# A change to a kernel

A Trainium2 kernel in raw Bass. Each change is traced through the code before it is run; then its result is given, and at the end why.

## The inputs

From the reference program:

~~~python
D_MODEL = 2048
BATCH = 1
SEQ = 512
DEPTH = 1
CTX_LEN = 256
GRID_W = 64
N_DIR = 2
D_MIX = D_MODEL
SSD_WIDTH = D_MIX // 2
GDN_WIDTH = D_MIX - SSD_WIDTH
SSD_HEAD_DIM = 64
SSD_HEADS = SSD_WIDTH // SSD_HEAD_DIM
SSD_GROUPS = 2
SSD_HEADS_PER_GROUP = SSD_HEADS // SSD_GROUPS
SSD_STATE = 128
SSD_CONV_DIM = SSD_WIDTH + 2 * SSD_GROUPS * SSD_STATE
GDN_HEAD_DIM = 128
GDN_HEADS = GDN_WIDTH // GDN_HEAD_DIM
GDN_CONV_DIM = 3 * GDN_WIDTH
CONV_K = 5
CHUNK = 128
EPS = 1e-6
OFF_XBC = D_MIX
OFF_DT = OFF_XBC + SSD_CONV_DIM
OFF_QKV = OFF_DT + N_DIR * SSD_HEADS
OFF_BETA = OFF_QKV + GDN_CONV_DIM
OFF_ALPHA = OFF_BETA + N_DIR * GDN_HEADS
IN_DIM = OFF_ALPHA + N_DIR * GDN_HEADS
DEPTH_2 = 2
PLE_DIM = 256
N_EVEN = (DEPTH_2 + 1) // 2
N_ODD = DEPTH_2 // 2
CHUNK_2 = 64
CONV_W = 4
A_DK = 128
A_WIDTH = D_MODEL // 2
A_HEADS = A_WIDTH // A_DK
A_DV = A_WIDTH // A_HEADS
A_QK = A_HEADS * A_DK
B_WIDTH = D_MODEL // 2
B_BLOCK = 128
B_BLOCKS = B_WIDTH // B_BLOCK
LRU_C = 8.0
def setup_inputs(seed=0):
    out = dict(first_inputs(seed))
    for name, value in second_inputs(seed + 1).items():
        if name != "x":
            out[name + "_2"] = value
    return out
def setup_inputs(seed=0):
    import zlib
    import numpy as np
    out = dict(_drawn_inputs(seed))
    spreads = {}
    factors = {'ctx': 3.457,
     'c_ctx': 4.806,
     'b_ada': 4.068,
     'post_norm_w': 3.183,
     'conv_ssd_b': 6.318,
     'ssd_d': 4.496,
     'ssd_norm_w': 3.596,
     'gdn_norm_w': 6.105,
     'e_norm_2': 4.794,
     'a_lb_logits_2': 8.0,
     'a_norm_2': 8.0,
     'b_conv_b_2': 3.45,
     'b_b_r_2': 8.0,
     'b_b_i_2': 5.551,
     'o_norm_2': 6.565,
     'c_conv_b_2': 200.0,
     'c_b_i_2': 64.0,
     'c_norm_2': 30.631,
     'ple_norm_2': 39.088,
     'final_norm_2': 20.534}
    for name, (base, spread) in spreads.items():
        noise = np.random.default_rng([zlib.crc32(name.encode()), seed]).standard_normal(out[name].shape)
        drawn = base * np.exp(spread * noise) if base else spread * noise
        out[name] = jnp.asarray(drawn.astype(out[name].dtype))
    for name, factor in factors.items():
        out[name] = (out[name] * factor).astype(out[name].dtype)
    return out
~~~

## The kernel

This version passes the check below. Parts that the changes do not touch are left out, as marked.

~~~python
from contextlib import ExitStack
import numpy as np
import concourse.bass as bass
from concourse import mybir
F32 = mybir.dt.float32
F32R = mybir.dt.float32r
ALU = mybir.AluOpType
ACT = mybir.ActivationFunctionType
AX = mybir.AxisListType
EXP_LN = "natural_log_exp_and_others"
P = 128
D = 2048
KD = D // P
LAT = 512
CTX = 256
# ... lines 16 to 18 left out
CHUNKS = TOK // P
CTX_CHUNKS = CTX // P
# ... lines 21 to 25 left out
        before = nc.snapshot_sems()
# ... lines 27 to 35 left out
    def __init__(self, sem, per=1, base=0):
        self.sem, self.per, self.base = sem, per, base
    def value(self, it, n):
        return it * self.per + (self.base + n)
def constants():
# ... lines 41 to 45 left out
    for lev in range(LEVELS):
        b = 1 << lev
        blk, half = r // (2 * b), (r // b) % 2
        low.append((blk[:, None] == blk[None, :]) & (half[:, None] == 1) & (half[None, :] == 0))
# ... lines 50 to 65 left out
GDN_H = 8
GDN_TABS = 5
PAIRS = GDN_H // 2
LC = CHUNKS - CTX_CHUNKS
# ... lines 70 to 77 left out
def gdn_stage(nc, consts, kq, kq_in, qkvT, tabs, cum_rows, gnorm, zT, yT, blocks_in, blocks_out, w_mix, y_ready, mix_part, kq_tile):
    ORDER = [list(range(CHUNKS)), [1, 0, 5, 4, 3, 2]]
    ident, ones, neg = consts["ident"], consts["ones"], consts["neg"]
    with ExitStack() as ctx:
        def sb(name, *shape):
            return ctx.enter_context(nc.sbuf_tensor("gdn_" + name, [P, *shape], F32))
        def sem(name):
            return nc.alloc_semaphore("gdn_" + name)
        q_n, k_n = [kq[i][:, 0:LAT] for i in range(2)], [kq[i][:, LAT:LAT + TOK] for i in range(2)]
        bank = [ctx.enter_context(nc.psum_tensor(f"gdn_bank{i}", [P, 512], F32)) for i in range(8)]
        with ExitStack() as late:
            def late_tile(name, *shape):
                return late.enter_context(nc.sbuf_tensor("mt_" + name, [P, *shape], F32R))
# ... lines 91 to 102 left out
        a_t, attn = [sb(f"a_t{i}", CHUNKS, 2, P) for i in range(4)], [sb(f"attn{i}", LC, 2, P) for i in range(4)]
        qdec = [sb(f"qdec{i}", LC, 2, P) for i in range(2)]
        v_tok, k_tok = [sb(f"v_tok{i}", CHUNKS, P) for i in range(4)], [sb(f"k_tok{i}", CHUNKS, P) for i in range(4)]
        y_by_d, x_by_d = [sb("y_m0", 2, 2, CHUNKS, P)], sb("x_m", 2, 2, CHUNKS, B64)
        blk, tri, part = sb("blk", B32, B32), sb("tri", B32, B32), sb("part", 16 * 16)
        ncum = sb("ncum", CHUNKS, 2, GDN_H)
        eps, ln_scale = sb("eps", 1), sb("ln_scale", 1)
        with ExitStack() as early:
            def split(part):
                return early.enter_context(nc.sbuf_tensor(f"mx_y_{part}", [P, MIX, LAT], F32R))
            y_hi, y_lo = split("hi"), split("lo")
            mix = Projection(nc, early, "mx", (y_hi, y_lo),
                             [Job("plain", w_mix, P * n, mix_part[n], stores=True, kd=MIX) for n in range(MIX_JOBS)],
                             4, None, acc=[[bank[0]], [bank[1]]], ahead=4)
            mix.buffers(nc, early, "mx")
# ... lines 118 to 128 stand in the diff
        squared, sums, norm_ln, inv_norm, normed = sem("squared"), sem("sums"), sem("norm_ln"), sem("inv_norm"), sem("normed")
        v_turned, v_copied, k_turned, k_copied = sem("v_turned"), sem("v_copied"), sem("k_turned"), sem("k_copied")
        dec_arg, dec_set, qdec_exp, q_decayed = sem("dec_arg"), sem("dec_set"), sem("qdec_exp"), sem("q_decayed")
        kq_ready, kk_ready, attn_set, a_set, a_turned_set = sem("kq_ready"), sem("kk_ready"), sem("attn_set"), sem("a_set"), sem("a_turned_set")
        gathered, blk_in, tri_init, part_set, tri_step = sem("gathered"), sem("blk_in"), sem("tri_init"), sem("part_set"), sem("tri_step")
# ... lines 134 to 140 stand in the diff
        S_STEPS = 2 * (CHUNKS - 1)
        O_STEPS = 2 * LC
        TRI_STEPS = B32 - 1
# ... lines 144 to 159 left out
        def _(sp):
            def load_kq(hd):
                if hd >= 2:
                    sp.wait_ge(kk_ready, 2 * (hd - 1))
# ... lines 164 to 170 left out
            def load_arg(hd):
                if hd >= 4:
                    sp.wait_ge(t6_ready, 2 * (hd // 2 - 1))
                sp.dma_start(a_t[hd % 4][:].rearrange("p c d q -> p (c d q)"), cum_rows[hd:hd + 1, :].to_broadcast([P, CHUNKS * 2 * P])
                             ).then_inc(arg_in[hd % 4], 16)
            def load_qdec(hd):
                if hd >= 4:
                    sp.wait_ge(o_ready, O_STEPS * (hd // 2 - 1))
                sp.dma_start(qdec[hd % 4][:].rearrange("p c d q -> p (c d q)"),
                             cum_rows[hd:hd + 1, CTX_CHUNKS * 2 * P:].to_broadcast([P, LC * 2 * P])).then_inc(qdec_in[hd % 4], 16)
            def load_z(j):
                sp.dma_start(z_in[:], zT[2 * j:2 * j + 2].rearrange("b p t -> p b t")).then_inc(z_loaded, 16)
            def gather(hd):
                j, hh = hd // 2, hd % 2
                sp.wait_ge(a_turned_set, hd + 1)
                for d in range(2):
                    dst = blocks_in[j % 2, d, hh]
                    for b in range(4):
                        rows = slice(b * B32, (b + 1) * B32)
                        src = a_t[hd % 4][rows, :, 0, rows] if d == 0 else a_turned[rows, :, rows]
# ... lines 191 to 205 left out
            def scatter_in(j):
                sp.wait_ge(tri_out, 64 * (j + 1))
                sp.wait_ge(cleared, 2 if j == 0 else 3)
                if j > 0:
                    sp.wait_ge(t6_ready, 2 * j)
                if j > 1:
                    sp.wait_ge(v_ready, STEPS * (j - 1))
# ... lines 213 to 221 left out
            mix.load_weights(sp, mix.ring)
# ... lines 223 to 233 left out
            mix.load_weights(sp, mix.chunks_at(mix_at["solved"]) + mix.ring + 2)
            scatter_out(0)
            mix.load_weights(sp, len(mix.chunks))
            scatter_in(0)
            sp.wait_ge(mix.chunk_done, len(mix.chunks))
# ... lines 239 to 242 left out
            mix.wait_stored(sp)
            for j in range(PAIRS):
# ... lines 245 to 256 left out
                if more and not ahead:
# ... lines 258 to 260 left out
                    sp.wait_ge(kk_ready, 2 * GDN_H)
# ... lines 262 to 284 left out
        def _(pe):
            def norms(p, between=None):
# ... lines 287 to 294 left out
                if p > 0:
                    pe.wait_ge(a_set, 2 * first)
                if p > 1:
                    pe.wait_ge(o_set, O_STEPS * (p - 1))
# ... lines 299 to 322 left out
            def products(hd):
# ... lines 324 to 326 left out
                for i in range(LC):
                    c = i + CTX_CHUNKS
# ... lines 329 to 331 left out
                if hd > 0:
                    pe.wait_ge(a_set, 2 * hd)
                for c in range(CHUNKS):
                    kc = k[:, c * P:(c + 1) * P]
                    last = pe.matmul(bank[6 + c // 4][:, (c % 4) * P:(c % 4 + 1) * P], kc, kc, start=True, stop=True)
                    if c in (3, 5):
                        last.then_inc(kk_ready, 1)
            def level5_t(j):
# ... lines 340 to 346 stand in the diff
                    for c in range(CHUNKS):
                        for d in range(2):
                            for pr in range(2):
                                g1, g2 = first_block(d, pr, B32)
                                at = (hh * CHUNKS + c) * B32
                                last = pe.matmul(bank[0][g2, at:at + B32], a_t[(2 * j + hh) % 4][g1, c, d, g2], x_m[g1, hh, c, d, in_block(g1)],
# ... lines 353 to 376 left out
            def level6_t(j, hh):
                pe.wait_ge(x5_set, 4 * (j + 1))
                for c in range(CHUNKS):
                    for d in range(2):
                        g1, g2 = first_block(d, 0, B64)
                        last = pe.matmul(bank[(3, 0)[hh]][g2, c * B64:(c + 1) * B64], a_t[(2 * j + hh) % 4][g1, c, d, g2], x_m[g1, hh, c, d, in_block(g1)],
# ... lines 383 to 394 left out
            def weights(j, hh):
                pe.wait_ge(k_grown, 2 * j + hh + 1)
                pe.wait_ge(y6_set, 4 * j + 2 * hh + 2)
                for b in range(3):
# ... lines 399 to 404 left out
                    if n >= 4:
                        pe.wait_ge(w_set, 6 * j + n - 3)
                    for c in range(2):
                        for d in range(2):
                            last = pe.matmul(out[:, c, d, :], w_neg[:, hh, 2 * b + c, d, :], y_m[j % 2][:, hh, 2 * b + c, d, :],
                                             start=True, stop=True)
# ... lines 411 to 417 stand in the diff
                        c = ORDER[d][n]
                        if n > 0:
                            if d == 0 and j < PAIRS - 1:
                                stay_busy(pe, bank[5], ones, 3)
                            pe.wait_ge(s_set, S_STEPS * j + 2 * n - 1 + d)
                        for hh in range(2):
                            out = bank[d][:, hh * P:(hh + 1) * P]
                            last = pe.matmul(out, y_m[j % 2][:, hh, c, d, :], v_tok[(2 * j + hh) % 4][:, c, :], start=True, stop=(n == 0))
                            if n > 0:
                                last = pe.matmul(out, w_neg[:, hh, c, d, :], state[:, (n - 1) % 2, hh, d, :], start=False, stop=True)
# ... lines 428 to 441 stand in the diff
                                out = bank[6 + d][:, hh * P:(hh + 1) * P]
                                pe.matmul(out, state[:, (n - 1) % 2, hh, d, :], qdec[(2 * j + hh) % 4][:, c - 2, d, :], start=True, stop=False)
                                last = pe.matmul(out, v_new[:, hh, d, :], attn[(2 * j + hh) % 4][:, c - 2, d, :], start=False, stop=True)
# ... lines 445 to 458 left out
            mix.pe_upto(pe, mix_at["norms"])
            norms(1, lambda: mix.pe_upto(pe, mix_at["between"]))
            mix.pe_upto(pe, mix.total)
            pe.wait_ge(mix.evacuated, MIX_JOBS)
            for j in range(PAIRS):
                more = j + 1 < PAIRS
                a, b = 2 * j + 2, 2 * j + 3
                if j in (1, 2):
                    pe.wait_ge(s_set, S_STEPS * j)
# ... lines 468 to 503 left out
            stay_busy(pe, bank[2], ones, 19)
        @block.scalar
        def _(act):
# ... lines 507 to 512 stand in the diff
                    act.wait_ge(normed, 2 * (hd - 1))
                act.activation(sq_k[hd % 2][:], k_n[hd % 2][:], ACT.Square).then_inc(squared, 1)
                act.activation(sq_q[hd % 2][:], q_n[hd % 2][:], ACT.Square).then_inc(squared, 1)
            def norms(p):
                for i, banks in enumerate(((4, 5, 6), (7, 5, 4))):
                    hd = 2 * p + i
                    for n, dst in enumerate((sq_k[i][:, 0:512], sq_k[i][:, 512:TOK], sq_q[i][:])):
                        act.wait_ge(sums, 3 * hd + n + 1)
                        act.activation(dst, bank[banks[n]][:, 0:dst.shape[1]], ACT.Ln, bias=eps[:, 0:1]).then_inc(norm_ln, 1)
# ... lines 522 to 531 left out
            def decay(hd, chunks=range(CHUNKS)):
                act.wait_ge(dec_arg, hd + 1)
                for c in chunks:
                    for d in range(2):
                        ins = act.activation(a_t[hd % 4][:, c, d, :], a_t[hd % 4][:, c, d, :], ACT.Exp, bias=ncum[:, c, d, hd:hd + 1])
# ... lines 537 to 563 left out
            def weights(j):
                for n in range(6):
                    hh, b = n // 3, n % 3
                    act.wait_ge(w_ready, 6 * j + n + 1)
                    act.activation(w_neg[:, hh, 2 * b:2 * b + 2].rearrange("p c d q -> p (c d q)"), bank[(3, 0, 1, 2)[n % 4]][:, :],
                                   ACT.Copy, scale=-1.0).then_inc(w_set, 1)
            def steps(j):
                for n in range(CHUNKS):
# ... lines 572 to 582 stand in the diff
                            act.wait_ge(o_ready, O_STEPS * j + 2 * (n - 2) + d + 1)
                            if n == 2 and d == 0 and j > 0:
                                act.wait_ge(stored, 32 * j)
# ... lines 586 to 602 left out
            def square(j):
                act.wait_ge(o_set, O_STEPS * (j + 1))
                act.activation(o_sq[:], o[:], ACT.Square).then_inc(o_squared, 1)
            def finish(j):
# ... lines 607 to 609 left out
                for hh in range(2):
                    act.wait_ge(o_sums, 2 * j + hh + 1)
                    act.activation(o_sq[:, hh, :], bank[hh][:, :], ACT.Ln, scale=1.0 / P, bias=eps[:, 0:1]).then_inc(o_ln, 1)
# ... lines 613 to 615 left out
                act.wait_ge(y_loaded, 16)
                for k in ks:
                    act.activation(y_hi[:, k, :], y_lo[:, k, :].bitcast(F32), ACT.Copy).then_inc(y_hi_set, 1)
# ... lines 619 to 624 stand in the diff
            copy(0, k_tok[0], k_turned, k_copied)
            decay(1)
            split_y(range(2, 4))
            copy(1, v_tok[1], v_turned, v_copied)
            split_y(range(4, 5))
            copy(1, k_tok[1], k_turned, k_copied)
            mix.split_high(act, 1)
            split_y(range(5, MIX))
            mix.split_high(act, mix.ring)
# ... lines 634 to 636 left out
            by_job(mix.act_upto, act, MIX)
            squares(3)
            by_job(mix.act_upto, act, mix_at["norms"])
            norms(1)
            by_job(mix.act_upto, act, mix_at["between"])
            decay(2)
            decay(3)
# ... lines 644 to 649 stand in the diff
                level5_t(j)
                if more:
                    copy(a, v_tok[a % 4], v_turned, v_copied)
                level5_y(j)
                if more:
                    copy(a, k_tok[a % 4], k_turned, k_copied)
# ... lines 656 to 659 left out
                if more:
                    copy(b, v_tok[b % 4], v_turned, v_copied)
                    copy(b, k_tok[b % 4], k_turned, k_copied)
# ... lines 663 to 679 left out
        def _(pool):
            def argument(hd):
                pool.wait_ge(arg_in[hd % 4], 16 * (hd // 4 + 1))
                pool.tensor_tensor(a_t[hd % 4][:], a_t[hd % 4][:], neg[:].unsqueeze(1).to_broadcast([P, CHUNKS, 2, P]), ALU.add).then_inc(dec_arg, 1)
            def queries(hd):
                pool.wait_ge(normed, 2 * hd + 2)
                pool.wait_ge(qdec_exp, hd + 1)
                pool.tensor_tensor(qdec[hd % 4][:], qdec[hd % 4][:], q_n[hd % 2][:].rearrange("p (c q) -> p c q", c=LC).unsqueeze(2)
                                   .to_broadcast([P, LC, 2, P]), ALU.mult).then_inc(q_decayed, 1)
# ... lines 689 to 701 left out
            for n in range(MIX_JOBS):
                mix.store(pool, n)
# ... lines 704 to 712 left out
            for n in range(len(tail.jobs)):
                tail.store(pool, n)
        @block.vector
# ... lines 716 to 724 stand in the diff
                dve.tensor_tensor(k_n[hd % 2][:], k_n[hd % 2][:], sq_k[hd % 2][:], ALU.mult).then_inc(normed, 1)
                dve.wait_ge(inv_norm, 3 * hd + 3)
                dve.wait_ge(squared, 2 * hd + 2)
                dve.tensor_tensor(q_n[hd % 2][:], q_n[hd % 2][:], sq_q[hd % 2][:], ALU.mult).then_inc(normed, 1)
            def decayed(hd):
                dve.wait_ge(dec_set, hd + 1)
                dve.wait_ge(kq_ready, hd + 1)
# ... lines 732 to 745 stand in the diff
                dve.transpose(a_turned[:], a_t[hd % 4][:, :, 1, :]).then_inc(a_turned_set, 1)
            def keys(j, t, dst, done):
                for hh in range(2):
                    hd = 2 * j + hh
                    dve.wait_ge(k_copied, 2 * (hd + 1))
                    dve.tensor_tensor(dst[:, hh], k_tok[hd % 4][:].unsqueeze(2).to_broadcast([P, CHUNKS, 2, P]),
                                       tabs[:, t, :, :, hd:hd + 1].to_broadcast([P, CHUNKS, 2, P]), ALU.mult).then_inc(done, 1)
            def triangle(j, n):
# ... lines 754 to 761 left out
                dve.tensor_tensor(outer, blk[0:TRI, 0:r, r:r + 1].to_broadcast([TRI, r, width]),
                                  tri[0:TRI, r:r + 1, r:B32].to_broadcast([TRI, r, width]), ALU.mult).then_inc(part_set, 1)
                dve.wait_ge(part_set, TRI_STEPS * j + n + 1)
                dve.tensor_tensor(tri[0:TRI, 0:r, r:B32], tri[0:TRI, 0:r, r:B32], outer, ALU.subtract).then_inc(tri_step, 1)
# ... lines 766 to 772 left out
            def steps(j, between):
                for n in range(CHUNKS):
                    for d in range(2):
                        c = ORDER[d][n]
                        between(n)
                        if n < CHUNKS - 1:
                            dve.wait_ge(s_ready, S_STEPS * j + 2 * n + d + 1)
                            if n >= 2:
                                dve.wait_ge(s_set, S_STEPS * j + 2 * n + d - 1)
                                if n >= 4:
                                    dve.wait_ge(o_ready, O_STEPS * j + 2 * (n - 4) + d + 1)
                            for hh in range(2):
                                hd = 2 * j + hh
                                s_new = bank[2 + d][:, hh * P:(hh + 1) * P]
                                if n == 0:
                                    ins = dve.tensor_copy(state[:, 0, hh, d, :], s_new)
                                else:
                                    if n == 1:
                                        dve.wait_ge(s_set, S_STEPS * j + d + 1)
                                    ins = dve.scalar_tensor_tensor(state[:, n % 2, hh, d, :], state[:, (n - 1) % 2, hh, d, :],
                                                                   tabs[:, 3, c, d, hd:hd + 1], s_new, ALU.mult, ALU.add)
                            ins.then_inc(s_set, 1)
                        between(n)
                        if n >= 4:
                            dve.wait_ge(o_ready, O_STEPS * j + 2 * (n - 2) + d + 1)
                            dve.wait_ge(o_set, O_STEPS * j + 4)
# ... lines 799 to 808 left out
            def split_y(ks):
                for k in ks:
                    dve.wait_ge(y_hi_set, k + 1)
                    dve.tensor_tensor(y_lo[:, k, :], y_lo[:, k, :].bitcast(F32), y_hi[:, k, :].bitcast(F32), ALU.subtract
                                      ).then_inc(mix.x_set, 1)
# ... lines 814 to 818 left out
            mix.split_low(dve, 1)
            split_y(range(2, MIX))
            mix.split_low(dve, mix.ring)
            for n in range(TRI_STEPS):
                triangle(0, n)
                mix.dve_upto(dve, (n + 1) * mix_at["solved"] // TRI_STEPS)
            norms(2)
            norms(3)
            mix.dve_upto(dve, mix.total)
            dve.wait_ge(mix.chunk_done, len(mix.chunks))
            dve.memset(y_by_d[1][:], 0.0).then_inc(cleared, 1)
            for j in range(PAIRS):
                more = j + 1 < PAIRS
# ... lines 832 to 845 stand in the diff
                def between(n):
                    for _ in range(2 if more and n >= 2 else 0):
                        if at[0] < TRI_STEPS:
# ... lines 849 to 854 left out
                if j == PAIRS - 2:
                    for k in range(TAIL):
                        dve.wait_ge(t_hi_set, k + 1)
                        dve.tensor_tensor(t_lo[:, k, :], t_lo[:, k, :].bitcast(F32), t_hi[:, k, :].bitcast(F32), ALU.subtract
# ... lines 859 to 863 left out
SSD_H = 16
# ... lines 865 to 870 left out
ML_H = 8
ML_CH = LAT // P
ML_E = 2
ML_TABS = 8
# ... lines 875 to 896 left out
def columns(cols, name, lo=0, n=None):
    for t, tile in enumerate(ROWS):
        at = 0
        for key, rows in tile:
            if key == name:
                return cols[:, t, at + lo:at + (rows if n is None else lo + n)]
            at += rows
    raise KeyError(name)
def opening_stage(nc, a, consts, cols, vec, x, x_inv, c_act, c_pad, u, tok, rows, sq, sum_sq, w_small, w_parts, h_dram, kept, raw, w, lead, wide01):
# ... lines 906 to 908 left out
    RING, ROWS_IN = len(w), 4
# ... lines 910 to 914 left out
    with ExitStack() as ctx:
        def sb(name, *shape, dt=F32):
            return ctx.enter_context(nc.sbuf_tensor("mod_" + name, [P, *shape], dt))
        def sem(name):
            return nc.alloc_semaphore("mod_" + name)
# ... lines 920 to 932 left out
        ident_in, others_in, rows_in, cleared = sem("ident_in"), sem("others_in"), sem("rows_in"), sem("cleared")
# ... lines 934 to 975 left out
        def _(pe):
# ... lines 977 to 1021 left out
            def project(ks):
                for k in ks:
# ... lines 1024 to 1028 left out
                    hi, lo = u[1]
# ... lines 1030 to 1083 left out
        def _(act):
# ... lines 1085 to 1102 left out
            for i in range(TILES):
                if i >= 2:
                    act.wait_ge(copied, 4 * (i - 1))
                act.dma_start(tok[:, i % 2, :], a["ctx"][0, i * P:(i + 1) * P, :] if i < CTX_CHUNKS else
                              a["x"][0, (i - CTX_CHUNKS) * P:(i - CTX_CHUNKS + 1) * P, :]).then_inc(tok_in[i % 2], 16)
                if i == 1:
                    act.wait_ge(c_loaded, 32)
                    act.wait_ge(cleared, 1)
# ... lines 1111 to 1125 left out
            act.activation(t0[:], t0[:], ACT.Ln, bias=1.0).then_inc(act_n, 1)
# ... lines 1127 to 1157 left out
        def _(pool):
# ... lines 1159 to 1161 left out
            pool.wait_ge(cleared, 2)
# ... lines 1163 to 1172 left out
        def _(dve):
            dve.memset(c_pad[:], 0.0).then_inc(cleared, 1)
            dve.memset(rows[:], 0.0).then_inc(cleared, 1)
# ... lines 1176 to 1259 left out
            dve.tensor_tensor(small_lo[:], w_small[:], small_hi[:].bitcast(F32), ALU.subtract).then_inc(small_lo_set, 1)
# ... lines 1261 to 1326 left out
class FirstWeights:
    EARLY, RING, MADE = 2, 4, 4
    def __init__(self, nc, chunk, lows):
# ... lines 1330 to 1334 left out
        self.done = nc.alloc_semaphore("first_chunk_done")
# ... lines 1336 to 1362 left out
class ZLead:
    RING = 4
    def __init__(self, nc, owner, w):
        self.source = w.rearrange("(k p) n -> p k n", p=P)
        self.chunks = list(range(self.RING))
        self.w, self.w_hi, self.w_lo = ([owner.enter_context(nc.sbuf_tensor(f"z_{nm}{r}", [P, Projection.CHUNK], dt, side="right"))
# ... lines 1369 to 1378 left out
    def split_low(self, dve):
        for r in self.chunks:
            dve.wait_ge(self.hi_set, r + 1)
            dve.tensor_tensor(self.w_lo[r][:], self.w[r][:], self.w_hi[r][:].bitcast(F32), ALU.subtract).then_inc(self.lo_set, 1)
# ... lines 1383 to 1391 left out
def project_stage(nc, name, x, segments, lat0=0, kd=KD, x_from=None, reload=None, context=None, gate=None, lead=None, kept=None,
# ... lines 1393 to 1397 left out
    R = C
# ... lines 1399 to 1402 left out
    with ExitStack() as ctx:
        def sb(nm, *shape, dt=F32):
            return ctx.enter_context(nc.sbuf_tensor(f"{name}_{nm}", [P, *shape], dt))
        def sem(nm):
            return nc.alloc_semaphore(f"{name}_{nm}")
# ... lines 1408 to 1462 left out
        def _(sp):
            def body(g, pl, it, final):
                w_v = g.w.rearrange("(k p) n -> p k n", p=P)
                for j in range(2 * C):
                    q, c = j // C, j % C
                    if g is not segments[0] or it > 0 or j > lead.order[-1]:
                        sp.wait_ge(lo_s, pl["lo"].value(it, j + 1 - R))
# ... lines 1470 to 1479 left out
        def _(pe):
            def body(g, pl, it, final):
                for j in range(2 * C):
# ... lines 1483 to 1487 left out
                    pe.wait_ge(lo_s, pl["lo"].value(it, j + 1))
# ... lines 1489 to 1493 left out
                    hi, lo = w_hi[j % R], w_lo[j % R]
# ... lines 1495 to 1592 left out
        def _(dve):
# ... lines 1594 to 1632 left out
            def body(g, pl, it, final):
                for q in range(2):
                    for c in range(C if not (final and q == 1) else 0):
# ... lines 1636 to 1640 left out
                        dve.tensor_tensor(w_lo[r][:], w[r][:], w_hi[r][:].bitcast(F32), ALU.subtract).then_inc(lo_s, 1)
# ... lines 1642 to 1691 left out
class Lead:
# ... lines 1693 to 1700 left out
        last = sorted((total - 1 - (total - 1 - r) % ring, r) for r in range(self.SLOTS))
# ... lines 1702 to 1713 left out
    def split_low(self, dve, chunks):
        for j in chunks:
            dve.wait_ge(self.hi_set, j + 1)
            dve.tensor_tensor(self.w_lo[j][:], self.w[j][:], self.w_hi[j][:].bitcast(F32), ALU.subtract).then_inc(self.lo_set, 1)
class Projection:
# ... lines 1719 to 1723 left out
        def sem(nm):
            return nc.alloc_semaphore(f"{name}_{nm}")
        def sb(nm, dt):
            return [ctx.enter_context(nc.sbuf_tensor(f"{name}_{nm}{r}", [P, self.CHUNK], dt)) for r in range(ring)]
# ... lines 1728 to 1823 left out
    def wait_stored(self, eng):
        for b in range(2):
            eng.wait_ge(self.stored[b], 16 * self.stores_in_all[b])
# ... lines 1827 to 1831 left out
    def pe_steps(self, pe, count):
        for _ in range(count):
# ... lines 1834 to 1850 left out
            hi, lo = self.w_hi[m % self.ring][:, here], self.w_lo[m % self.ring][:, here]
# ... lines 1852 to 1887 left out
    def split_low(self, eng, upto):
        while self.los < min(upto, len(self.chunks)):
            m = self.los
            eng.wait_ge(self.hi_set, m + 1)
            eng.tensor_tensor(self.w_lo[m % self.ring][:], self.w[m % self.ring][:], self.w_hi[m % self.ring][:].bitcast(F32),
                              ALU.subtract).then_inc(self.lo_set, 1)
# ... lines 1894 to 1962 left out
class GateColumns:
# ... lines 1964 to 1967 left out
        def sb(name, *shape):
            return ctx.enter_context(nc.sbuf_tensor("fg_" + name, [P, *shape], F32))
        def sem(name):
            return nc.alloc_semaphore("fg_" + name)
# ... lines 1972 to 1981 left out
    def load(self, sp):
        a, NS, N = self.a, self.NS, self.N
        for dst, ssd, gdn in ((self.bias, "ssd_dt_bias", "gdn_dt_bias"), (self.rate, "ssd_a_log", "gdn_a_log")):
            sp.dma_start(dst[:, 0:NS], a[ssd].rearrange("l d h -> l (d h)").to_broadcast([P, NS])).then_inc(self.loaded, 16)
            sp.dma_start(dst[:, NS:N], a[gdn].rearrange("l d h -> l (d h)").to_broadcast([P, self.NG])).then_inc(self.loaded, 16)
# ... lines 1987 to 1990 left out
    def wait_stored(self, sp):
        sp.wait_ge(self.rows_out, 16 * 2 * CHUNKS)
# ... lines 1993 to 2032 left out
    def act_logs(self, act):
# ... lines 2034 to 2042 left out
        act.activation(e[:], e[:], ACT.Ln, bias=1.0).then_inc(self.act_n, 1)
# ... lines 2044 to 2051 left out
        for lo, n in ((0, SSD_H), (self.NS, GDN_H)):
# ... lines 2053 to 2063 left out
        order, self.before = [], {}
# ... lines 2065 to 2086 left out
        self.at, passed = {}, 0
# ... lines 2088 to 2093 left out
def ssd_stage(nc, a, consts, u, w_z, raw, cum_split, gdn_tabs, tabs, cum_rows, xbcT, norm_w, zT, yT, kq_tile, kq, kq_in, qkvT, made, lead):
    ORDER = [list(range(CHUNKS)), [1, 0, 5, 4, 3, 2]]
    EXPO_BANK = [0, 1, 5, 6]
    RING = 4
    ident, ones, neg = consts["ident"], consts["ones"], consts["neg"]
    with ExitStack() as ctx:
        def sb(name, *shape):
            return ctx.enter_context(nc.sbuf_tensor("ssd_" + name, [P, *shape], F32))
        def sem(name):
            return nc.alloc_semaphore("ssd_" + name)
        x_in, b_in, c_in = sb("x_in", GB, TOK), sb("b_in", TOK), sb("c_in", LAT)
        x_tok, b_tok = kq_tile[:].rearrange("p (c f) -> p c f", c=CHUNKS), sb("b_tok", CHUNKS, P)
        cb, ncum = sb("cb", LC, P), sb("ncum", CHUNKS, 2, SSD_H)
# ... lines 2107 to 2109 left out
        bank = [ctx.enter_context(nc.psum_tensor(f"ssd_bank{i}", [P, 512], F32)) for i in range(8)]
# ... lines 2111 to 2129 left out
        loaded, skip_in, skip_set, consts_set = sem("loaded"), sem("skip_in"), sem("skip_set"), sem("consts_set")
# ... lines 2131 to 2141 left out
        def heads(t, c, d, g, lo=0, n=HPG):
# ... lines 2143 to 2146 left out
        def _(sp):
# ... lines 2148 to 2167 left out
            sp.dma_start(row[:], a["ssd_d"].to_broadcast([P, SSD_H])).then_inc(skip_in, 16)
# ... lines 2169 to 2190 left out
        def _(pe):
            def expo_sums(g, n):
                N = MASKS * g + n
                c, half, d = n // 4, n // 2 % 2, n % 2
# ... lines 2195 to 2204 left out
            def outputs(g, pr):
                c, half = pr // 2, pr % 2
# ... lines 2207 to 2286 left out
        def _(act):
# ... lines 2288 to 2297 left out
            act.wait_ge(consts_set, 1)
            for g in range(SSD_G):
                for r in range(TURNS):
# ... lines 2301 to 2306 left out
                    else:
                        lo = 4 * (r - CHUNKS)
# ... lines 2309 to 2325 left out
                for n in range(MASKS):
                    N = MASKS * g + n
                    c, half, d = n // 4, n // 2 % 2, n % 2
# ... lines 2329 to 2342 left out
                act.activation(inv[:], bank[2][:, :], ACT.Ln, scale=1.0 / GW, bias=eps[:, 0:1]).then_inc(inv_ln, 1)
# ... lines 2344 to 2350 left out
        def _(pool):
            pool.wait_ge(gates.dve_n, 15)
            for g in range(SSD_G):
                for i in range(ADDS):
# ... lines 2355 to 2359 left out
                    pool.tensor_tensor(by_head(x_w[:, d, :]), by_head(x_tok[:, c, :]),
                                       heads(1, c, d, g).unsqueeze(2).to_broadcast([P, HPG, SSD_P]), ALU.mult).then_inc(xw_set, 1)
# ... lines 2362 to 2370 left out
                for n in range(MASKS):
# ... lines 2372 to 2379 left out
                    pool.tensor_tensor(c_grow[:, n % 4, :, :], grow[:, n % 2, :, :], c_in[:, c * P:(c + 1) * P].unsqueeze(1)
                                       .to_broadcast([P, 4, P]), ALU.mult).then_inc(cgrow_set, 1)
        @block.vector
        def _(dve):
            dve.memset(eps[:], EPS).then_inc(consts_set, 1)
# ... lines 2385 to 2389 left out
            dve.tensor_scalar(ncum[:], tabs[:, 3], -1.0, None, ALU.mult).then_inc(skip_set, 1)
# ... lines 2391 to 2397 left out
            for g in range(SSD_G):
                hs = slice(g * HPG, (g + 1) * HPG)
                dve.tensor_copy(halves[:, g, :, 0], cum_hi[:, :, :, hs].bitcast(F32)).then_inc(halves_set, 1)
                dve.tensor_tensor(halves[:, g, :, 1], cum[:, :, :, hs], cum_hi[:, :, :, hs].bitcast(F32), ALU.subtract).then_inc(halves_set, 1)
# ... lines 2402 to 2410 left out
            for g in range(SSD_G):
# ... lines 2412 to 2414 left out
                for i in range(ADDS):
# ... lines 2416 to 2418 left out
                    if j > 0:
                        dve.wait_ge(h_set, n - 1)
                        n_decayed += 1
                        dve.tensor_tensor(by_head(h_state[:, d, slot(j), :]), by_head(h_state[:, d, slot(j - 1), :]),
                                          heads(2, c, d, g).unsqueeze(2).to_broadcast([P, HPG, SSD_P]), ALU.mult).then_inc(h_decayed, 1)
# ... lines 2424 to 2431 left out
                def masked(n):
# ... lines 2433 to 2437 left out
                    dve.tensor_tensor(expo[:, n % 2, :, :], bank[EXPO_BANK[n % 4]][:, :].rearrange("p (i q) -> p i q", i=4),
                                      neg[:, n % 2, :].unsqueeze(1).to_broadcast([P, 4, P]), ALU.add).then_inc(expo_set, 1)
# ... lines 2440 to 2472 left out
        self.ones, self.h, self.sum_sq, self.gain, self.proj, self.inv, self.eps, self.bank = ones, h, sum_sq, gain, proj, inv, eps, bank
        self.made = made
        def sem(nm):
            return nc.alloc_semaphore(f"{name}_{nm}")
# ... lines 2477 to 2502 left out
HG_CH = LAT // P
# ... lines 2504 to 2513 left out
        self.inv, self.eps, self.bank = inv, eps, bank
        self.base = proj.chunk_end[lead - 1]
        self.mix_part = mix_part
        def sem(nm):
            return nc.alloc_semaphore(f"{name}_{nm}")
# ... lines 2519 to 2657 left out
        for hd in range(HG_H):
# ... lines 2659 to 2666 left out
        for hd in range(HG_H):
# ... lines 2668 to 2691 left out
def even_stage(nc, a, consts, cols, vec, h, h_dram, mix_part, y_first, y_dram, slots, following, p_tok, p_in, u, make_tail):
# ... lines 2693 to 2699 left out
    with ExitStack() as ctx:
        def sb(name, *shape, dt=F32):
            return ctx.enter_context(nc.sbuf_tensor("ev_" + name, [P, *shape], dt))
        def sem(name):
            return nc.alloc_semaphore("ev_" + name)
# ... lines 2705 to 2713 left out
        state, decay_end = sb("state", HG_CH - 1, P), sb("decay_end", HG_CH)
# ... lines 2715 to 2721 left out
        attn, q_grow, k_end, k_end_tok = (h[:, n, :] for n in range(6, 10))
# ... lines 2723 to 2765 left out
        inv_turned, inv_col_set, rest_set, cleared = sem("inv_turned"), sem("inv_col_set"), sem("rest_set"), sem("cleared")
# ... lines 2767 to 2828 left out
        def _(pe):
# ... lines 2830 to 2845 left out
            def level(hd, n):
# ... lines 2847 to 2864 left out
                else:
                    half = 1 << lev
# ... lines 2867 to 3005 left out
        def _(pool):
            def keys(lev, hd):
                pool.wait_ge(gap_exp, 2 * (LEVELS - 1) * hd + 2 * lev)
                if lev >= 3:
                    pool.wait_ge(scores, (LEVELS + 1) * hd + lev)
                pool.tensor_tensor(first_half(k_lev[:, lev % 2, :], lev), first_half(k_of(hd), lev), first_half(gap[:, lev % 2, :], lev),
                                   ALU.mult).then_inc(k_lev_set, 1)
# ... lines 3013 to 3031 left out
        def _(dve):
# ... lines 3033 to 3046 left out
            def gaps(lev, hd):
                half = 1 << lev
# ... lines 3049 to 3160 left out
def odd_stage(nc, a, consts, cols, h, qk_dram, v_dram, y_dram, sum_sq, lead, following, p_tok, p_in, u, make_tail):
# ... lines 3162 to 3166 left out
    SW = ML_SW
# ... lines 3168 to 3170 left out
    with ExitStack() as ctx:
        def sb(name, *shape, dt=F32, owner=ctx):
            return owner.enter_context(nc.sbuf_tensor("od_" + name, [P, *shape], dt))
        def sem(name):
            return nc.alloc_semaphore("od_" + name)
# ... lines 3176 to 3181 left out
        tabs = sb("tabs", ML_TABS, ML_CH, ML_H)
        og, z = sb("og", ML_E, LAT), sb("z", ML_E, LAT)
        bank = [ctx.enter_context(nc.psum_tensor(f"od_bank{i}", [P, 512], F32)) for i in range(4)]
# ... lines 3185 to 3208 left out
        def rows8(name, *shape):
            return early.enter_context(nc.sbuf_tensor("od_" + name, [ML_H, *shape], F32))
# ... lines 3211 to 3221 left out
        score, k_w, state = sb("score", ML_CH, P, owner=late), sb("k_w", ML_CH, P, owner=late), sb("state", ML_CH - 1, SW, owner=late)
# ... lines 3223 to 3228 left out
        grow_set, floor_set, expo_set, w_set = sem("grow_set"), sem("floor_set"), sem("expo_set"), sem("w_set")
# ... lines 3230 to 3510 left out
        self.kind, self.at, self.w, self.col = kind, at, w, col
        self.kd, self.width = (2, 2 * P) if kind == "embed" else (KD, P)
        self.chunks = self.kd * self.width // Projection.CHUNK
class Tail:
    RING, STATS_LAG, EARLY, FIRST_X = 6, 7, 2, 6
    NEXT_MADE = 8
    def __init__(self, nc, owner, a, consts, cols, h, i, w_out, y_dram, sum_sq, lead, p_tok, p_in, u, u_space, h_dram=None, out=None,
# ... lines 3518 to 3533 left out
        def sb(name, *shape, dt=F32):
            return owner.enter_context(nc.sbuf_tensor(f"ta{i}_{name}", [P, *shape], dt))
        def sem(name):
            return nc.alloc_semaphore(f"ta{i}_{name}")
# ... lines 3538 to 3644 left out
    def tensor(self, pe, second_free=None, third_free=None):
        acc, jobs, RING = self.acc, self.jobs, self.RING
        pe.wait_ge(self.p_set, 2)
        for n, job in enumerate(jobs):
# ... lines 3649 to 3655 left out
            for k in range(job.kd):
# ... lines 3657 to 3665 left out
                for b in range(job.width // P):
                    at = k % rows * job.width + b * P
                    hi, lo = self.w_hi[m % RING][:, at:at + P], self.w_lo[m % RING][:, at:at + P]
# ... lines 3669 to 3864 left out
def kernel_program(nc, a, out):
# ... lines 3866 to 3871 left out
    with ExitStack() as ctx:
        def sb(name, *shape):
            return ctx.enter_context(nc.sbuf_tensor(name, [P, *shape], F32))
# ... lines 3875 to 3882 left out
        def split_pair(owner, name, *shape):
            return [owner.enter_context(nc.sbuf_tensor(f"{name}_{part}", [P, *shape], F32R)) for part in ("hi", "lo")]
# ... lines 3885 to 3890 left out
        with ExitStack() as first:
# ... lines 3892 to 3900 left out
            with ExitStack() as gates:
                z_space = first.enter_context(ExitStack())
                raw_gates = gates.enter_context(nc.sbuf_tensor("raw_gates", [P, CHUNKS, GATES], F32))
                with ExitStack() as inner:
                    def half(owner, name, part, n):
                        return owner.enter_context(nc.sbuf_tensor(f"{name}_{part}", [P, KD, n], F32R))
# ... lines 3907 to 3997 left out
        def first_tail(owner):
            owner.enter_context(nc.sbuf_tensor("sum_sq_pad", [P, LAT], F32))
# ... lines 4000 to 4032 left out
~~~

## The check

Each version is built for the chip and then run in the instruction-level simulator with its race detector on. The run must end, and the outputs must be finite and agree with the reference within bounds. A version can fail by a data race, a semaphore race, a deadlock, NaN or inf, wrong values, a read of memory that it has not written, or a refusal by the build. The simulator fills memory that was never written with NaN and refuses most reads of bytes that still belong to an earlier tile.

## Change 1, to the kernel above

~~~diff
--- before.py
+++ after.py
@@ -118,11 +118,11 @@
         y_by_d.append(sb("y_m1", 2, 2, CHUNKS, P))
         y_m, x_m = [tile[:].rearrange("p d h c q -> p h c d q") for tile in y_by_d], x_by_d[:].rearrange("p d h c q -> p h c d q")
         qdec += [sb(f"qdec{i}", LC, 2, P) for i in range(2, 4)]
-        k_end, v_new, state = sb("k_end", 2, CHUNKS, 2, P), sb("v_new", 2, 2, P), sb("state", 2, 2, 2, P)
+        v_end, v_new, state = sb("v_end", 2, 2, P), sb("v_new", 2, 2, P), sb("state", 2, 2, 2, P)
         w_neg, z_in, o, o_sq = sb("w_neg", 2, CHUNKS, 2, P), sb("z_in", 2, LAT), sb("o", 2, LAT), sb("o_sq", 2, LAT)
         t5, t6 = sb("t5", 2, CHUNKS, B32), sb("t6", 2, CHUNKS, B64)
         y_loaded, y_hi_set = sem("y_loaded"), sem("y_hi_set")
-        consts_set, cleared, ncum_set = sem("consts_set"), sem("cleared"), sem("ncum_set")
+        consts_set, cleared, ncum_set, beta_ln = sem("consts_set"), sem("cleared"), sem("ncum_set"), sem("beta_ln")
         v_in = [sem(f"v_in{i}") for i in range(2)]
         arg_in, qdec_in = [sem(f"arg_in{i}") for i in range(4)], [sem(f"qdec_in{i}") for i in range(4)]
         z_loaded, stored = sem("z_loaded"), sem("stored")
@@ -134,7 +134,7 @@
         tri_turned, tri_out, spread_x, spread_y = sem("tri_turned"), sem("tri_out"), sem("spread_x"), sem("spread_y")
         t5_ready, t5_set, y5_ready, x5_ready, y5_set, x5_set = (sem(n) for n in ("t5_ready", "t5_set", "y5_ready", "x5_ready", "y5_set", "x5_set"))
         t6_ready, t6_set, y6_ready, y6_set = sem("t6_ready"), sem("t6_set"), sem("y6_ready"), sem("y6_set")
-        k_grown, k_ended, w_ready, w_set = sem("k_grown"), sem("k_ended"), sem("w_ready"), sem("w_set")
+        k_grown, w_ready, w_set, v_end_set = sem("k_grown"), sem("w_ready"), sem("w_set"), sem("v_end_set")
         v_ready, v_set, s_ready, s_set, o_ready, o_set = (sem(n) for n in ("v_ready", "v_set", "s_ready", "s_set", "o_ready", "o_set"))
         o_squared, o_sums, o_ln, o_inv, o_normed, y_set = (sem(n) for n in ("o_squared", "o_sums", "o_ln", "o_inv", "o_normed", "y_set"))
         STEPS = 2 * CHUNKS
@@ -340,7 +340,7 @@
                 pe.wait_ge(spread_x, 16 * 4 * (j + 1))
                 pe.wait_ge(a_set, 4 * (j + 1))
                 if j > 0:
-                    pe.wait_ge(v_set, STEPS * j)
+                    pe.wait_ge(v_set, O_STEPS * j)
                     pe.wait_ge(s_set, S_STEPS * j)
                     pe.wait_ge(o_ln, 2 * j)
                 for hh in range(2):
@@ -411,7 +411,6 @@
                     last.then_inc(w_ready, 1)
             def steps(j):
                 pe.wait_ge(w_set, 6 * (j + 1))
-                pe.wait_ge(k_ended, 2 * (j + 1))
                 pe.wait_ge(q_decayed, 2 * (j + 1))
                 for n in range(CHUNKS):
                     for d in range(2):
@@ -428,14 +427,15 @@
                         last.then_inc(v_ready, 1)
                     for d in range(2):
                         c = ORDER[d][n]
-                        pe.wait_ge(v_set, STEPS * j + 2 * n + d + 1)
                         if n < CHUNKS - 1:
+                            pe.wait_ge(v_end_set, S_STEPS * j + 2 * n + d + 1)
                             for hh in range(2):
-                                last = pe.matmul(bank[2 + d][:, hh * P:(hh + 1) * P], k_end[:, hh, c, d, :], v_new[:, hh, d, :],
+                                last = pe.matmul(bank[2 + d][:, hh * P:(hh + 1) * P], k_tok[(2 * j + hh) % 4][:, c, :], v_end[:, hh, d, :],
                                                  start=True, stop=True)
                             last.then_inc(s_ready, 1)
                         if c >= CTX_CHUNKS:
                             at = 2 * (n - CTX_CHUNKS) + d
+                            pe.wait_ge(v_set, O_STEPS * j + at + 1)
                             if at >= 2:
                                 pe.wait_ge(o_set, O_STEPS * j + at - 1)
                             for hh in range(2):
@@ -507,6 +507,7 @@
             act.preload_act_table_set(EXP_LN)
             act.wait_ge(consts_set, 2)
             act.wait_ge(ncum_set, 1)
+            act.activation(ncum[:], ncum[:], ACT.Ln).then_inc(beta_ln, 1)
             def squares(hd):
                 act.wait_ge(kq_in[hd % 2], 32 * (hd // 2 + 1))
                 if hd >= 2:
@@ -572,11 +573,15 @@
                     for d in range(2):
                         c = ORDER[d][n]
                         act.wait_ge(v_ready, STEPS * j + 2 * n + d + 1)
-                        for hh in range(2):
-                            hd = 2 * j + hh
-                            ins = act.activation(v_new[:, hh, d, :], bank[d][:, hh * P:(hh + 1) * P], ACT.Copy,
-                                                 scale=tabs[:, 0, c, d, hd:hd + 1])
-                        ins.then_inc(v_set, 1)
+                        if n < CHUNKS - 1:
+                            for hh in range(2):
+                                hd = 2 * j + hh
+                                ins = act.activation(v_end[:, hh, d, :], bank[d][:, hh * P:(hh + 1) * P], ACT.Copy,
+                                                     scale=tabs[:, 2, c, d, hd:hd + 1])
+                            ins.then_inc(v_end_set, 1)
+                        if c >= CTX_CHUNKS:
+                            act.activation(v_new[:, :, d, :], bank[d][:, 0:256].rearrange("p (h q) -> p h q", h=2), ACT.Copy
+                                           ).then_inc(v_set, 1)
                     for d in range(2):
                         c = ORDER[d][n]
                         if 2 <= n < 4:
@@ -619,6 +624,7 @@
             squares(0)
             squares(1)
             norms(0)
+            act.wait_ge(ncum_set, 2)
             decay(0)
             copy(0, v_tok[0], v_turned, v_copied)
             split_y(range(0, 2))
@@ -644,6 +650,7 @@
             by_job(mix.act_upto, act, mix_at["solved"])
             turn_tri(0)
             by_job(mix.act_upto, act, mix.total)
+            mix.wait_stored(act)
             for j in range(PAIRS):
                 more = j + 1 < PAIRS
                 a, b = 2 * j + 2, 2 * j + 3
@@ -716,9 +723,12 @@
         def _(dve):
             dve.memset(eps[:], EPS).then_inc(consts_set, 1)
             dve.memset(ln_scale[:], float(-0.5 * np.log(P))).then_inc(consts_set, 1)
-            dve.tensor_scalar(ncum[:], tabs[:, 4], -1.0, None, ALU.mult).then_inc(ncum_set, 1)
+            dve.tensor_scalar(ncum[:], tabs[:, 0], 1.0e-38, None, ALU.max).then_inc(ncum_set, 1)
             dve.memset(x_by_d[:], 0.0).then_inc(cleared, 1)
             dve.memset(y_by_d[0][:], 0.0).then_inc(cleared, 1)
+            dve.wait_ge(beta_ln, 1)
+            dve.tensor_tensor(ncum[:], ncum[:], tabs[:, 4], ALU.subtract).then_inc(ncum_set, 1)
+            dve.tensor_tensor(tabs[:, 2], tabs[:, 2], tabs[:, 0], ALU.mult).then_inc(ncum_set, 1)
             def norms(hd):
                 dve.wait_ge(inv_norm, 3 * hd + 2)
                 dve.wait_ge(squared, 2 * hd + 1)
@@ -732,14 +742,10 @@
                 dve.tensor_tensor(attn[hd % 4][:], bank[4][:, :].rearrange("p (c q) -> p c q", c=LC).unsqueeze(2)
                                   .to_broadcast([P, LC, 2, P]), a_t[hd % 4][:, CTX_CHUNKS:CHUNKS], ALU.mult).then_inc(attn_set, 1)
                 dve.wait_ge(attn_set, hd + 1)
-                for c in range(CHUNKS):
-                    if c in (0, 4):
-                        dve.wait_ge(kk_ready, 2 * hd + 1 + c // 4)
-                    for d in range(2):
-                        ins = dve.scalar_tensor_tensor(a_t[hd % 4][:, c, d, :], bank[6 + c // 4][:, (c % 4) * P:(c % 4 + 1) * P],
-                                                       tabs[:, 0, c, d, hd:hd + 1], a_t[hd % 4][:, c, d, :], ALU.mult, ALU.mult)
-                    if c in (3, 5):
-                        ins.then_inc(a_set, 1)
+                for half, (lo, n) in enumerate(((0, 4), (4, 2))):
+                    dve.wait_ge(kk_ready, 2 * hd + 1 + half)
+                    dve.tensor_tensor(a_t[hd % 4][:, lo:lo + n], bank[6 + half][:, 0:n * P].rearrange("p (c q) -> p c q", c=n)
+                                      .unsqueeze(2).to_broadcast([P, n, 2, P]), a_t[hd % 4][:, lo:lo + n], ALU.mult).then_inc(a_set, 1)
                 dve.wait_ge(a_set, 2 * (hd + 1))
                 if hd > 0:
                     dve.wait_ge(gathered, 16 * 8 * hd)
@@ -832,14 +838,12 @@
                 a, b = 2 * j + 2, 2 * j + 3
                 if j > 0:
                     dve.wait_ge(v_ready, STEPS * j)
-                    dve.wait_ge(s_ready, S_STEPS * j)
                 keys(j, 1, w_neg, k_grown)
                 level5_x(j)
                 if more:
                     decayed(a)
                 if not more:
                     tail.split_low(dve, len(tail.chunks))
-                keys(j, 2, k_end, k_ended)
                 if more:
                     decayed(b)
                 at = [0]
~~~

### Trace

1. The hunks in order.
   - Allocation: `k_end` (2·6·2·128·4 = 12288 B) goes and `v_end` (2·2·128·4 = 2048 B) takes its place, so every later tile moves down 10240 B. Semaphore `beta_ln` is added.
   - Semaphores: `k_ended` out, `v_end_set` in.
   - PE `level5_t`: the `v_set` target becomes `O_STEPS * j`.
   - PE `steps`: the `k_ended` wait goes, state matmuls use `k_tok` and `v_end`, and the waits are split.
   - ACT: in-place `Ln` on `ncum`; two outputs from `bank[d]`; `ncum_set` 2 before `decay(0)`; `mix.wait_stored(act)`.
   - DVE: `ncum` built in two steps, `tabs[:, 2]` scaled in place, two wide multiplies into `a_t`, the `s_ready` wait and `keys(j, 2, ...)` removed.

2. Is the algebra kept? Before, `v_new` = beta·u, `attn` = qk·decay, and `a_t` became kk·beta·decay. The beta scalar was per partition of `a_t`. Now `a_t` = exp(row + neg + ln beta − cum), the same partition factor. `attn` therefore carries beta on its partition, the contraction index against `v_new`, which now holds bare u. The product is unchanged. `a_t` times kk again gives kk·beta·decay. For the state, (k·t2)ᵀ(beta·u) equals kᵀ(t2·beta·u), with `tabs[:, 2]` now t2·beta. Scaling either operand on the contracted token axis is equal.

3. Can `Ln` go bad? The maximum with 1.0e-38 keeps the argument positive; its log is about −87.5, so it is finite. Exp and Ln share the loaded set `EXP_LN`. The Trainium skill's page on activation LUTs measures exp at up to 165 ULP, about 1e-5 relative, on a factor that already went through Exp.

4. Startup order. DVE issues `consts_set` 1 and 2, `ncum_set` 1, two memsets, then waits `beta_ln` 1. ACT needs only `consts_set` 2 and `ncum_set` 1, both issued earlier, so no cycle. DVE's subtract raises `ncum_set` to 2 and the tabs multiply to 3. One engine makes all of them in order, so a value of 2 means the subtract is done. `act.wait_ge(ncum_set, 2)` stands before `decay(0)`, the first bias read shown.

5. Is `tabs[:, 2]` ordered before ACT reads it in `steps(0)`, given no wait for 3? ACT waits `v_ready`. PE raised that after `level5_t(0)` had waited `a_set` 4, raised by DVE much later than the multiply. DVE's queue is strict FIFO and the semaphore fires on completion, so the chain orders it.

6. `decayed`: half 0 is chunks 0..3 from `bank[6][:, 0:512]`, half 1 chunks 4..5 from `bank[7][:, 0:256]`. Waits are `kk_ready` 2hd+1 and 2hd+2, matching the increments at c = 3 and 5. Shapes are [P,4,2,P] and [P,2,2,P]. One PSUM input per instruction is legal. `a_set` still gains 2 per head, and `attn_set` still precedes the overwrite of `a_t`.

7. PE/ACT steps, j = 0.
   - n = 0, d = 0: chunk 0. ACT writes `v_end` and `v_end_set` = 1; chunk below 2, so no `v_new`. PE waits 1.
   - n = 2: chunks 2 and 5. ACT raises `v_end_set` to 5 and 6 and `v_set` to 1 and 2. PE waits 5 then 1, later 6 then 2.
   - n = 5: no `v_end`; `v_set` becomes 7, 8; at = 6, 7, and PE waits 7, 8.
   - Totals are 10 = `S_STEPS` and 8 = `O_STEPS`, so pair bases match.

8. Can PE rewrite `bank[d]` while ACT still reads it? For n < 2 the sole read raises `v_end_set`. For n = 2..4 both are waited. For n = 5 the sole read raises `v_set`, and the next pair waits `O_STEPS * j`. Every read is closed before the next write.

9. Can ACT overwrite `v_end` or `v_new` too early? At n+1 it waits `v_ready`, raised by matmuls issued after the step n readers. The skill's TensorE page states that matmuls complete in program order, so those reads are finished.

10. Who wrote `k_tok` before PE reads it? `keys(j, 1, ...)` waits `k_copied`, raises `k_grown`, and PE `weights` waits on it before `steps(j)`. Reuse: head a = 2j+2 takes the slot of head 2j−2. ACT copies it after `level5_t(j)` and `level5_y(j)`, whose PE work follows `steps(j-1)`. The waits inside those ACT functions are left out, but `v_tok` is copied earlier in the same place and is read by `steps(j-1)` until n = 5, later than the last `k_tok` read. The removed DVE wait `s_ready >= S_STEPS * j` repeats what DVE `steps(j-1)` waited at n = 4, d = 1: S_STEPS·(j−1)+10.

11. The moved tiles alias the `early` memory if, as the indents suggest, that scope has closed. Counted from its base, `v_end` is at 20480, `v_new` 22528, `state` 24576, `w_neg` 28672–40960, `z_in` to 45056, `o` to 49152, `o_sq` to 53248, `t5` to 54784, `t6` to 57856. `MIX` and `CHUNK` are not printed. With 8 and 512, `y_hi`/`y_lo` end at 32768, the ring at 57344, and output staging follows. `t5` was at 63488, beyond all of it; now `t5` and `t6` lie over the ring and the start of staging.

12. Are the first writers ordered? DVE waits `mix.chunk_done` for all chunks before `w_neg`, and `w_neg` ends at 40960, below staging. ACT now runs `mix.wait_stored(act)` before the pair loop, covering `t5`, `t6`, `v_end`, `v_new`, `o`. SP already waits stored before its pair loop. A DVE writer of `t6` would follow ACT through `t5_set` and PE.

13. Can the new ACT wait deadlock? Mix stores need matmuls and evacuations, all issued before ACT's wait. Pool's lines 689–701 are left out. `queries(0)` and `queries(1)` must precede reloading `q_n`, which `squares(3)` needs earlier on ACT. Later `qdec` slots alias `early` and are loaded behind SP's wait on `mix.chunk_done`. Nothing printed makes a store depend on ACT's loop.

14. No fault is found. The riskiest new access is ACT's write of the moved `t5`/`t6` over mix buffers, closed by `mix.wait_stored(act)`. The second is the double read of `bank[d]`, closed by the `v_end_set` and `v_set` waits. The unseen level-6 and pool lines leave some doubt; the forecast is a pass.

Verdict before the run: it passes the check (chance of passing: 82 in 100).

### Result

The version passed the check. It also gave the right result on a Trainium2 chip.

## Why change 1 passed

A near version failed with a data race:

~~~text
RaceCondition: Single-core race (core 0)
WRITE(gdn_t6) without proper synchronization with prior op READ(mx_out0) that updates mx_stored0 to 64, but this WRITE only waited on mx_stored0 >= 48 since its last clear or decrement (1 increments before that are not counted). The prior op is SDMA packets on SWDGE queue 0 (qPoolDynamic) engines 0,1,2,3,4,5,6,7,8,9,10,11,12,13,14,15 (#32 on engine 0).
[cut]
~~~

From that version to this one:

~~~diff
--- before.py
+++ after.py
@@ -651,4 +651,5 @@
             turn_tri(0)
             by_job(mix.act_upto, act, mix.total)
+            mix.wait_stored(act)
             for j in range(PAIRS):
                 more = j + 1 < PAIRS
~~~

Replacing `k_end` (12288 B per partition) with `v_end` (2048 B) moves every later tile down 10240 B. `t6` then overlaps memory of the mix projection. That projection's output buffers are drained by stores issued from Pool, and a store can still be reading when the pair loop starts. The passing version puts `mix.wait_stored(act)` between `by_job(mix.act_upto, act, mix.total)` and the loop, so ACT waits for every store in both buffers.

The near version differs only by lacking that line. Its message names `WRITE(gdn_t6)` against `READ(mx_out0)`, a store on the Pool queue that takes `mx_stored0` to 64, while the write was covered only to 48, one increment of 16 short. The writer of `t6` is not printed; it is likely ACT or something ordered behind ACT, because a wait on ACT cures it.

The rule is in the message and in the Trainium skill's DMA page: only the full completion count shows that a DMA has finished. In the kernel before the change the trace's sum puts `t5` and `t6` 10240 B higher, likely clear of these buffers; the buffer sizes are not printed.

The trace in hindsight. The forecast was right. Steps 11 and 12 decided it: they recounted the moved tiles, put `t6` at 54784 to 57856 over the start of staging, and named `mix.wait_stored(act)` as the closing line, which the near run confirms. Step 11 rested on assumed values for `MIX` and `CHUNK`, and its "beyond all of it" on an unprinted staging size. Step 12 guessed the writer of `t6`. Step 10 named left-out ACT waits, though ACT's printed wait on `v_ready` at n = 5 of `steps(j-1)` already puts the last `k_tok` reads, PE's at n = 4, before its copy. Step 13 guessed at left-out Pool lines. The pass settles these doubts for this version, including the order of Pool's work and the absence of a deadlock.

To carry over. When a tile changes size in a scope that reuses freed memory, recompute the offsets of all later tiles. For each one that now lies over a DMA's source buffer, find the wait for the last store's full count ahead of its first writer.
